# A change to a kernel

A Trainium2 kernel in Tile for eight cores. Each change is traced through the code before it is run; then its result is given, and at the end why.

## The inputs

From the reference program:

~~~python
D_MODEL = 1024
BATCH = 1
SEQ = 1024
DEPTH = 1
D_PLE = 256
RET_HEAD_DIM = 128
RET_WIDTH = D_MODEL // 2
RET_HEADS = RET_WIDTH // RET_HEAD_DIM
RET_CHUNK = 128
RWKV_HEAD_DIM = 64
RWKV_WIDTH = D_MODEL - RET_WIDTH
RWKV_HEADS = RWKV_WIDTH // RWKV_HEAD_DIM
DECAY_LORA = 64
AAA_LORA = 64
GATE_LORA = 128
D_FF = ((8 * D_MODEL + 3 * 256 - 1) // (3 * 256)) * 256
RET_COLS = 4 * RET_WIDTH
RWKV_COLS = 3 * RWKV_WIDTH + DECAY_LORA + AAA_LORA + GATE_LORA
IN_COLS = RET_COLS + RWKV_COLS
NORM_EPS = 1e-6
RET_GN_EPS = 1e-5
RWKV_GN_EPS = 64e-5
kernel_name = "hybrid_retention_rwkv7_parallel_heads"
_first_inputs = setup_float32
_narrow_inputs = setup_float32
~~~

The reference program's inputs, by name, type and shape, before any split over the cores:

~~~text
x: bfloat16 [1, 1024, 1024]
p: bfloat16 [1, 1, 1024, 256]
norm_mix_w: bfloat16 [1, 1024]
w_in: bfloat16 [1, 1024, 3840]
ret_norm_w: bfloat16 [1, 512]
rw_mu: bfloat16 [1, 1792]
rw_w0: bfloat16 [1, 512]
rw_w2: bfloat16 [1, 64, 512]
rw_a0: bfloat16 [1, 512]
rw_a2: bfloat16 [1, 64, 512]
rw_g2: bfloat16 [1, 128, 512]
rw_k_k: bfloat16 [1, 512]
rw_k_a: bfloat16 [1, 512]
rw_r_k: bfloat16 [1, 8, 64]
rw_ln_w: bfloat16 [1, 512]
rw_ln_b: bfloat16 [1, 512]
w_o: bfloat16 [1, 1024, 1024]
norm_ffn_w: bfloat16 [1, 1024]
w_gate: bfloat16 [1, 1024, 2816]
w_up: bfloat16 [1, 1024, 2816]
w_down: bfloat16 [1, 2816, 1024]
norm_ple_w: bfloat16 [1, 1024]
w_ple_gate: bfloat16 [1, 1024, 1024]
w_ple_up: bfloat16 [1, 256, 1024]
final_norm_w: bfloat16 [1024]
~~~

## The kernel

This version passes the check below. Parts that the changes do not touch are left out, as marked.

~~~python
from contextlib import ExitStack
import numpy as np
import ml_dtypes
import concourse.bass as bass
from concourse import mybir
from concourse.libnrt import PhysicalAddress
from concourse.replica_groups import get_dma_mask_from_physical, logical_to_physical_core_id
BF = mybir.dt.bfloat16
F32 = mybir.dt.float32
ALU = mybir.AluOpType
ACT = mybir.ActivationFunctionType
ALL8 = ("core_a", "core_b", "hbm")
GROUPS = [list(range(8))]
LC = 0.5 * float(np.exp(-0.5))
# ... lines 15 to 31 left out
    ident = np.eye(128, dtype=np.float32)
# ... lines 33 to 36 left out
    le = (i[:, None] <= i[None, :]).astype(np.float32)
    gt = (i[:, None] > i[None, :]).astype(np.float32)
    sel1 = np.zeros((128, 64), np.float32)
# ... lines 40 to 47 left out
    pack = np.concatenate([ident, rot, lt, le, gt, sel1, ident64, half, gtc, idc], axis=1).astype(bf)
    pos = np.arange(1024, dtype=np.float64)
    ang = 1.0 / (10000.0 ** np.linspace(0.0, 1.0, 64))
    ph = np.repeat(ang.astype(np.float32), 2)[:, None].astype(np.float64) * pos[None, :]
# ... lines 52 to 58 left out
def kernel(tc, ins, outs):
    nc = tc.nc
    out = outs[0]
    V, S, G, PE, SP = nc.vector, nc.scalar, nc.gpsimd, nc.tensor, nc.sync
    pid = nc.partition_id()
# ... lines 64 to 68 left out
    def mm(o, l, r, start=True, stop=True, skip=False):
        return PE.matmul(o, lhsT=l, rhs=r, start=start, stop=stop, skip_group_check=skip)
    chain = []
    def wdma(o, i, window=2):
# ... lines 73 to 84 left out
    with wpool as wp, pool as kp, ExitStack() as wu_stack, tc.psum_pool(name="ps1", bufs=1) as pp:
        wg = wp.tile([128, 8, 2816], BF, name="wg")
        wo = wp.tile([128, 8, 1024], BF, name="wo")
        pack = kp.tile([128, 898], BF, name="pack")
        xo = kp.tile([128, 1024], BF, name="xo")
        nmr = kp.tile([8, 128], BF, name="nmr")
        vr = kp.tile([25, 128], BF, name="vr")
        vecf = kp.tile([128, 40], F32, name="vecf")
        mixT = [kp.tile([128, 4, 128], BF, name=f"mixT{h}") for h in range(2)]
        up = kp.tile([128, 1024], BF, name="up")
# ... lines 95 to 101 stand in the diff
        lt = pack[:, 256:384]
        le = pack[:, 384:512]
        sel1 = pack[:, 640:704]
        sel0 = pack[:, 704:768]
        half = pack[:, 768:770]
        gtc = pack[:, 770:834]
        idc = pack[:, 834:898]
        SP.dma_start(out=xo[:], in_=ins["x"][0])
        SP.dma_start(out=nmr[:], in_=ins["norm_mix_w"][0].rearrange("(k p) -> k p", p=128))
        SP.dma_start(out=pack[:], in_=pack_d[:, :])
# ... lines 112 to 122 stand in the diff
            rcol = p1.tile([128, 3], F32, name="rcol")
            wa2 = p1.tile([128, 64], BF, name="wa2")
# ... lines 125 to 127 left out
            lnw = p1.tile([128, 64], BF, name="lnw")
            lnb = p1.tile([128, 64], BF, name="lnb")
            rnw = p1.tile([128, 512], BF, name="rnw")
            win = ins["w_in"][0].rearrange("(k p) c -> p k c", p=128)
            V.memset(ones[:], 1.0)
# ... lines 133 to 138 stand in the diff
            def late(o, i):
                d = S.dma_start(out=o, in_=i)
# ... lines 141 to 145 left out
                )
            def twice(n):
# ... lines 148 to 154 stand in the diff
            SP.dma_start(out=twice(2), in_=dup(mu[bass.ds(1024 + pid * 64, 64)].rearrange("(o p) -> o p", o=1)))
            for n, name in ((4, "rw_w0"), (5, "rw_a0"), (6, "rw_k_k"), (7, "rw_k_a")):
# ... lines 157 to 162 left out
            wdma(w4[:, :, 0:64], win[:, :, bass.ds(2048 + pid * 64, 64)])
            wdma(w4[:, :, 64:128], win[:, :, bass.ds(2560 + pid * 64, 64)])
            wdma(w3[:, :, 64:128], win[:, :, bass.ds(3072 + pid * 64, 64)])
            wdma(w3[:, :, 0:64], win[:, :, bass.ds(1024 + pid * 64, 64)])
# ... lines 167 to 173 stand in the diff
            wdma(lnb[:], ins["rw_ln_b"][0:1, :].partition_broadcast(128))
            wdma(rnw[:], ins["ret_norm_w"][0:1, :].partition_broadcast(128))
            wdma(wgate[:], win[:, :, 1536:2048])
            wdma(g2[:], ins["rw_g2"][0])
# ... lines 178 to 183 left out
            wur = ins["w_up"][0].rearrange("(k p) f -> p k f", p=128)
            def wload(dst, src):
                for f0 in range(0, 2816, 512):
                    fn = min(512, 2816 - f0)
                    for k in range(0, 8, 4):
                        wdma(dst[:, k : k + 4, f0 : f0 + fn], src[:, k : k + 4, f0 : f0 + fn])
            wload(wg, wgr)
            wdma(fnw[:], ins["final_norm_w"].rearrange("(o d) -> o d", o=1).partition_broadcast(128))
            if True:
                def bank(n, b, dt=F32, w=512):
                    return pp.tile([128, w], dt, name=n, tag=f"b{b}", bufs=1)
                class Two:
                    def __init__(self, n, b):
                        self.t = [bank(f"{n}_{h}", b + h) for h in range(2)]
                    def __getitem__(self, idx):
                        p, f = idx
# ... lines 200 to 209 stand in the diff
                V.tensor_scalar(xn[:], xo[:], st[:, 2:3], None, op0=ALU.mult)
                pnm = bank("pnm", 1, BF, 40)
                PE.transpose(pnm[:, 0:8], nmr[:], ident[0:8, 0:8])
                V.tensor_copy(vecf[:, 16:24], pnm[:, 0:8])
                pt = bank("ptx", 0, BF, 1024)
                for k in range(8):
                    PE.transpose(pt[:, k * 128 : (k + 1) * 128], xn[:, k * 128 : (k + 1) * 128], ident)
                xnO = p1.tile([128, 8, 128], BF, name="xnO")
                V.tensor_tensor(
                    xnO[:], pt[:].rearrange("p (k t) -> p k t", k=8), vecf[:, 16:24].unsqueeze(2).broadcast_to([128, 8, 128]), op=ALU.mult
# ... lines 220 to 230 stand in the diff
                om = p1.tile([128, 10], F32, name="om")
                V.tensor_scalar(om[:, 0:4], vecf[:, 0:4], -1.0, 1.0, op0=ALU.mult, op1=ALU.add)
                V.tensor_scalar(om[:, 4:6], vecf[:, 4:6], 0.5, None, op0=ALU.mult)
                V.tensor_scalar(om[:, 6:7], vecf[:, 6:7], -1.0, None, op0=ALU.mult)
                V.tensor_scalar(om[:, 7:8], vecf[:, 7:8], 0.5, None, op0=ALU.mult)
# ... lines 236 to 241 stand in the diff
                def fil(n):
                    for _ in range(min(n, len(queue))):
                        queue.pop(0)()
                def proj_one(dst, w, h, k):
                    mm(
                        dst[:].rearrange("p (r t) -> p r t", r=4),
                        w[:, k, 0:128],
                        xnA[:, 1 + 4 * h : 5 + 4 * h, k, :],
                        start=(k == 0),
                        stop=(k == 7),
                    )
                def proj(dst, w, h):
                    for k in range(8):
                        proj_one(dst, w, h, k)
                def wt(n):
                    return p1.tile([128, 512], BF, name=n, tag="s_" + n, bufs=1)
                def c64(n, tag, bufs=2):
                    return p1.tile([128, 8, 64], BF, name=n, tag=tag, bufs=bufs)
                def flat(t):
                    return t[:].rearrange("p c t -> p (c t)")
                def f32(n):
# ... lines 263 to 269 stand in the diff
                kn, sq, at, am, bt, m_, kt, rt, rkk = (wt(n) for n in ("kn", "sq", "at", "am", "bt", "m_", "kt", "rt", "rkk"))
                bb, k2 = am, m_
                ta, Gp, Gi, Gf = (s1(n) for n in ("ta", "Gp", "Gi", "Gf"))
                r_ = p1.tile([128, 512], BF, name="r_")
                k_ = p1.tile([128, 512], BF, name="k_")
                vtok = p1.tile([128, 8, 128], BF, name="vtok")
                Wa = p1.tile([128, 8, 128], BF, name="Wa")
# ... lines 277 to 295 left out
                        rs2 = pm.tile([128, 1024], BF, name="rs" + nm, tag="rp", bufs=5)
# ... lines 297 to 299 left out
                def v_tok():
                    pv = bank("pv", 5, BF, 1024)
                    for c in range(8):
# ... lines 303 to 315 stand in the diff
                    V.tensor_scalar(gdb[:], gd[:], 0.5, 0.5, op0=ALU.mult, op1=ALU.add)
                mats = {}
                def masked(nm, lh, rh, mask):
                    psm = Two("psm" + nm, 6)
                    for c in range(8):
                        H, t0 = where(c)
                        T = slice(t0, t0 + 128)
                        mm(psm[ALLP, c * 128 : (c + 1) * 128], lh[H, T], rh[H, T])
                    dst = p1.tile([128, 8, 128], BF, name=nm + "T", tag="m_" + nm, bufs=1)
                    for g in range(2):
                        G4 = slice(4 * g, 4 * g + 4)
                        mb = mask.unsqueeze(1).broadcast_to([128, 4, 128])
                        if nm == "ak":
                            V.tensor_tensor(dst[:, G4], psm.t[g][:].rearrange("p (c t) -> p c t", c=4), mb, op=ALU.mult)
                        else:
# ... lines 331 to 337 stand in the diff
                    XT12 = c64("XT12", "XT12", 1)
                    G.tensor_copy(XT12[P2], idc[P2].unsqueeze(1).broadcast_to([64, 8, 64]))
                    S.copy(XT12[0:64].rearrange("p c t -> p (c t)"), p21[0:64, :])
                    mats["XT12"] = XT12
                def w_keys():
# ... lines 343 to 356 left out
                def tokens(nm, src):
                    ptt = bank("pt" + nm, 5, BF)
                    for j in range(4):
                        PE.transpose(ptt[:, j * 128 : (j + 1) * 128], src[:, j * 128 : (j + 1) * 128], ident)
                    tk = p1.tile([128, 4, 128], BF, name=nm)
                    S.copy(tk[:].rearrange("p j f -> p (j f)"), ptt[:])
                    mats[nm] = tk
                def where(c):
                    g, j = divmod(c, 4)
                    return slice(64 * g, 64 * g + 64), j * 128
                def block_mm(dst, lh, rh, start=True):
                    for c in range(8):
# ... lines 369 to 388 stand in the diff
                def shift4(s, h):
                    P, H = slice(64 * s, 64 * s + 64), slice(64 * h, 64 * h + 64)
                    hh = (r_, k_)[s]
                    if h == 0:
                        V.tensor_copy(hh[H, 0:1], t4[s][H, 0:1])
                    else:
                        V.scalar_tensor_tensor(hh[H, 0:1], ps4[0][P, 511:512], vecf[P, 0:1], t4[s][H, 0:1], op0=ALU.mult, op1=ALU.add)
                    V.scalar_tensor_tensor(hh[H, 1:512], ps4[h][P, 0:511], vecf[P, 0:1], t4[s][H, 1:512], op0=ALU.mult, op1=ALU.add)
                def lora(h):
# ... lines 398 to 448 stand in the diff
                V.reciprocal(n2[:], n2[:])
                n2c = n2[:].rearrange("p h j -> p (h j)")
                n2b = n2c.unsqueeze(2).broadcast_to([128, 8, 64])
# ... lines 452 to 458 stand in the diff
                        H, t0 = where(c)
# ... lines 460 to 478 stand in the diff
                        B = slice(64 * b, 64 * b + 64)
                        PE.transpose(pxt[B, c * 64 : c * 64 + 64], X[B, c, :], ident[B, B])
                XT = c64("xt0", "XT")
                S.copy(flat(XT), pxt[:])
                for h in range(2):
# ... lines 484 to 490 stand in the diff
                psX, psXT = bank("psX", 2), bank("psXT", 3)
                psT = bank("psT", 4)
                for lev in range(1, 6):
# ... lines 494 to 496 left out
                    if lev < 5:
                        block_mm(psXT, X, XT)
                        XTn = c64(f"xt{lev}", "XT")
                        S.copy(flat(XTn), psXT[:])
                        XT = XTn
# ... lines 502 to 537 stand in the diff
                V.tensor_copy(ph[0:64, 9:10], cmid[64:128, 0:1])
# ... lines 539 to 564 stand in the diff
                yr = p1.tile([128, 8, 64], BF, name="yr", tag="s_Gi", bufs=1)
                rktok = p1.tile([128, 8, 128], BF, name="rktok")
                Rf = p1.tile([128, 8, 64], F32, name="Rf", tag="f", bufs=6)
                Rb = p1.tile([128, 8, 64], BF, name="Rb", tag="s_Gp", bufs=1)
                sm = p1.tile([128, 8, 128], BF, name="sm", tag="m_ak", bufs=1)
                def rope(nm, sc):
# ... lines 571 to 573 left out
                    for h in range(2):
                        T = slice(h * 512, (h + 1) * 512)
# ... lines 576 to 579 left out
                def ret_tokens():
                    pk = bank("pk", 0, BF, 1024)
                    for c in range(8):
                        PE.transpose(pk[:, c * 128 : (c + 1) * 128], qk["k"][:, c * 128 : (c + 1) * 128], ident)
                    S.activation(flat(rktok), pk[:], ACT.Copy, scale=rcol[:, 0:1])
                def ret_update():
                    psU = bank("psU", 4)
                    for c in range(7):
                        mm(psU[:, c * 64 : (c + 1) * 64], rktok[:, c, :], vtok[:, c, 0:64])
                    return psU
                def ret_state(psU, cs):
                    for c in cs:
                        if c == 0:
                            V.tensor_copy(Rf[:, 1, :], psU[:, 0:64])
                        else:
                            V.scalar_tensor_tensor(Rf[:, c + 1, :], Rf[:, c, :], rcol[:, 2:3], psU[:, c * 64 : (c + 1) * 64], op0=ALU.mult, op1=ALU.add)
                def ret_scores():
                    pss = Two("pss", 0)
                    for c in range(8):
                        C = slice(c * 128, (c + 1) * 128)
                        mm(pss[ALLP, C], qk["k"][:, C], qk["q"][:, C])
                    return pss
                def ret_mask(pss, g):
                    G4 = slice(4 * g, 4 * g + 4)
                    V.tensor_tensor(
                        sm[:, G4], pss.t[g][:].rearrange("p (j t) -> p j t", j=4), rmask[:].unsqueeze(1).broadcast_to([128, 4, 128]), op=ALU.mult
                    )
                def ret_out():
                    psR = bank("psR", 5)
                    for c in range(8):
                        O = slice(c * 64, (c + 1) * 64)
                        mm(psR[:, O], sm[:, c, :], vtok[:, c, 0:64], stop=(c == 0))
                        if c > 0:
                            mm(psR[:, O], qk["q"][:, c * 128 : (c + 1) * 128], Rb[:, c, :], start=False)
                    S.activation(flat(yr), psR[:], ACT.Copy, scale=rcol[:, 1:2])
# ... lines 615 to 666 stand in the diff
                def ret_gate_mm():
                    psg = bank("psg", 0)
                    for k in range(8):
                        mm(psg[:], xnO[:, k, :], wgate[:, k, :], start=(k == 0), stop=(k == 7))
                    S.activation(gth[:], psg[:], ACT.Tanh, scale=0.5)
                    return psg
# ... lines 673 to 676 left out
                def rwkv_gate():
                    psg2 = bank("psg2", 5)
                    mm(psg2[:], gdb[:], g2[:])
                    S.copy(gsb[:], psg2[:])
                def ple_up():
# ... lines 682 to 685 left out
                    psu = Two("psu", 0)
                    for h in range(2):
                        for k in range(2):
# ... lines 689 to 696 stand in the diff
                for j in range(4):
                    mm(pn2[:, 2 * j : 2 * j + 2], rkk[:, j * 128 : (j + 1) * 128], rkw[:])
                V.tensor_copy(sb[:], pn2[:, 0:8].rearrange("p (j h) -> p h j", h=2))
# ... lines 700 to 745 stand in the diff
                for n in range(4):
                    bs = p1.tile([128, 6], F32, name=f"br{n}", tag="br", bufs=4)
# ... lines 748 to 762 stand in the diff
                for f in range(8):
                    mm(pxs(f), xo[:, f * 128 : (f + 1) * 128], ident, start=(f % 4 == 0), skip=True)
                def w_out(ks):
# ... lines 766 to 778 stand in the diff
            wdr = ins["w_down"][0].rearrange("(k p) f -> p k f", p=128)
            for k in range(0, 22, 2):
                wdma(wdn[:, k : k + 2], wdr[:, k : k + 2])
# ... lines 782 to 861 left out
            with tc.collective(replica_groups=GROUPS, shared_outs=[wo[:]], sems=1) as cc:
                for arm in tc.SwitchCoreId([mybir.EngineType.Pool]):
# ... lines 864 to 866 left out
                    if rank:
                        mask = get_dma_mask_from_physical(arm.pa.phys, root)
                        cc.remote_dma(wv[:, rank, :], yo[:], remote_sem=cc.sems[0], pid=rpa.pnc, routing_id=rpa.rid, dma_engine_mask=mask)
                    else:
                        cc.wait_entry_barrier(synchronizes=[wo[:]])
# ... lines 872 to 875 left out
                        cc.wait_inc(cc.sems[0], total, acquire=[wo[:]])
            SP.dma_start(out=outv[:, 0, :], in_=yo[:])
            SP.dma_start(out=outv[:, 1:8, :], in_=wv[:, 1:8, :])
~~~

## The check

Each version is built for the chip and then run in the instruction-level simulator with its race detector on. The run must end, and the outputs must be finite and agree with the reference within bounds. A version can fail by a data race, a semaphore race, a deadlock, NaN or inf, wrong values, a read of memory that it has not written, or a refusal by the build. The simulator fills memory that was never written with NaN and refuses most reads of bytes that still belong to an earlier tile. Tile gives a tile its slot at its first write; tiles of one tag take their slots in the order in which the code first writes them, while other ready work may be reordered; a deadlock over slots is found when the kernel is built.

## Change 1, to the kernel above

~~~diff
--- before.py
+++ after.py
@@ -95,7 +95,7 @@
         gsb = kp.tile([128, 512], BF, name="gsb")
         ones = kp.tile([128, 128], BF, name="ones")
         mhalf = kp.tile([128, 8], F32, name="mhalf")
-        eps = kp.tile([128, 2], F32, name="eps")
+        eps = kp.tile([128, 3], F32, name="eps")
         fnw = kp.tile([128, 1024], BF, name="fnw")
         ident = pack[:, 0:128]
         rotm = pack[:, 128:256]
@@ -112,11 +112,12 @@
         mu = ins["rw_mu"][0]
         with tc.sbuf_pool(name="p1", bufs=1) as p1, ExitStack() as pm_stack:
             pm = pm_stack.enter_context(tc.sbuf_pool(name="pm", bufs=1, side="right"))
-            w5 = pm.tile([128, 8, 256], BF, name="w5")
+            w5 = pm.tile([128, 8, 128], BF, name="w5")
             w4 = pm.tile([128, 8, 128], BF, name="w4")
             w3 = pm.tile([128, 8, 128], BF, name="w3")
             wq = pm.tile([128, 8, 128], BF, name="wq")
             wk = pm.tile([128, 8, 128], BF, name="wk")
+            w5g = p1.tile([128, 8, 128], BF, name="w5g")
             wgate = p1.tile([128, 8, 512], BF, name="wgate")
             trig = pm.tile([128, 2048], BF, name="trig")
             rmask = p1.tile([128, 128], BF, name="rmask")
@@ -133,6 +134,7 @@
             V.memset(mhalf[:], -0.5)
             V.memset(eps[:, 0:1], 1e-6)
             V.memset(eps[:, 1:2], 64e-5)
+            V.memset(eps[:, 2:3], 1e-5)
             sq0 = pm.tile([128, 1024], BF, name="sq0", tag="e2", bufs=4)
             st = p1.tile([128, 8], F32, name="st")
             sqi = S.activation(sq0[:], xo[:], ACT.Square, accum_out=st[:, 0:1])
@@ -148,7 +150,7 @@
                 return vr[n : n + 1, :].rearrange("o (h f) -> o h f", h=2)
             def dup(v):
                 return v.unsqueeze(1).broadcast_to([1, 2, 64])
-            wdma(w5[:, :, 0:128], win[:, :, 3584:3712])
+            wdma(w5[:], win[:, :, 3584:3712])
             SP.dma_start(out=vr[1:2, :], in_=mu[1536:1664].rearrange("(o p) -> o p", o=1))
             SP.dma_start(out=vr[3:4, :], in_=mu[1664:1792].rearrange("(o p) -> o p", o=1))
             SP.dma_start(out=twice(0), in_=mu[0:1024].rearrange("(o s w) -> o s w", o=1, s=2)[:, :, bass.ds(pid * 64, 64)])
@@ -167,7 +169,7 @@
             wdma(wq[:], win[:, :, bass.ds((pid // 2) * 128, 128)])
             wdma(wk[:], win[:, :, bass.ds(512 + (pid // 2) * 128, 128)])
             wdma(trig[:], trig_d[:, :])
-            wdma(w5[:, :, 128:256], win[:, :, 3712:3840])
+            wdma(w5g[:], win[:, :, 3712:3840])
             wdma(rmask[:], rmask_d[bass.ds(pid // 2, 1), :, :].rearrange("o p f -> (o p) f"))
             wdma(rcol[:], rcol_d[bass.ds(pid // 2, 1), :, :].rearrange("o p f -> (o p) f"))
             wdma(lnw[:], ins["rw_ln_w"][0:1, :].partition_broadcast(128))
@@ -200,10 +202,6 @@
                         h = f.start // 512
                         return self.t[h][p, f.start - 512 * h : f.stop - 512 * h]
                 ALLP = slice(0, 128)
-                def warm(n):
-                    pwm = bank("pwm", 7)
-                    for _ in range(n):
-                        mm(pwm[:], ident, pack[:, 128:640])
                 V.tensor_scalar(st[:, 1:2], st[:, 0:1], 1.0 / 1024, 1e-6, op0=ALU.mult, op1=ALU.add)
                 G.tensor_tensor(st[:, 2:3], st[:, 1:2], mhalf[:, 0:1], op=ALU.pow)
                 xn = pm.tile([128, 1024], BF, name="xn", tag="e2", bufs=4)
@@ -220,11 +218,19 @@
                 )
                 xnA = pm.tile([128, 9, 8, 128], BF, name="xnA")
                 V.memset(xnA[:, 0, :, :], 0.0)
-                with tc.collective(replica_groups=GROUPS, shared_outs=[xnA[:, 1:9]], sems=1) as cc:
+                lrA = pm.tile([128, 9, 128], BF, name="lrA")
+                V.memset(lrA[:, 0, :], 0.0)
+                lrO = p1.tile([128, 128], BF, name="lrO")
+                plr = bank("plr", 2, F32, 128)
+                for k in range(8):
+                    mm(plr[:], w5[:, k, 0:128], xnO[:, k, :], start=(k == 0), stop=(k == 7))
+                S.copy(lrO[:], plr[:])
+                with tc.collective(replica_groups=GROUPS, shared_outs=[xnA[:, 1:9], lrA[:, 1:9]], sems=2) as cc:
                     inc = cc.remote_dma_broadcast_einops(xnA[:, 1:9], xnO[:], remote_sem=cc.sems[0], repeat="R p k t -> S p R k t")
+                    inc2 = cc.remote_dma_broadcast_einops(lrA[:, 1:9], lrO[:], remote_sem=cc.sems[1], repeat="R p t -> S p R t")
                     cc.wait_inc(cc.sems[0], inc, acquire=[xnA[:, 1:9]])
-                warm(26)
-                pvr = bank("pvr", 2, BF, 40)
+                    cc.wait_inc(cc.sems[1], inc2, acquire=[lrA[:, 1:9]])
+                pvr = bank("pvr", 3, BF, 40)
                 PE.transpose(pvr[:, 0:25], vr[:], ident[0:25, 0:25])
                 V.tensor_copy(vecf[:, 0:9], pvr[:, 0:9])
                 V.tensor_copy(vecf[:, 24:40], pvr[:, 9:25])
@@ -236,6 +242,8 @@
                 V.tensor_scalar(om[:, 8:9], vecf[:, 7:8], -0.5, 1.0, op0=ALU.mult, op1=ALU.add)
                 rkw = p1.tile([128, 2], BF, name="rkw")
                 V.tensor_scalar(rkw[:], half, vecf[:, 8:9], None, op0=ALU.mult)
+                prevc = p1.tile([128, 8], BF, name="prevc")
+                V.tensor_copy(prevc[:].unsqueeze(1), xnA[:, bass.ds(pid, 1), :, 127])
                 manual = ExitStack()
                 manual.enter_context(tc.manual_schedule(engines={mybir.EngineType.PE, mybir.EngineType.Activation, mybir.EngineType.DVE}))
                 queue = []
@@ -263,7 +271,7 @@
                     return p1.tile([128, 512], F32, name=n, tag="f", bufs=6)
                 def s1(n):
                     return p1.tile([128, 512], BF, name=n, tag="s_" + n, bufs=1)
-                t5 = pm.tile([128, 1024], F32, name="t5", tag="t3", bufs=1)
+                t5 = pm.tile([128, 1024], BF, name="t5", tag="e2", bufs=4)
                 h5 = pm.tile([128, 1024], BF, name="h5", tag="e2", bufs=4)
                 t3 = pm.tile([128, 1024], F32, name="t3", tag="t3", bufs=1)
                 vT = pm.tile([128, 1024], BF, name="vT", tag="e2", bufs=4)
@@ -303,13 +311,11 @@
                         PE.transpose(pv[:, c * 128 : (c + 1) * 128], vT[:, c * 128 : (c + 1) * 128], ident)
                     S.copy(flat(vtok), pv[:])
                 def gd_gate():
-                    prevc = p1.tile([128, 8], BF, name="prevc")
-                    V.tensor_copy(prevc[:].unsqueeze(1), xnA[:, bass.ds(pid, 1), :, 127])
                     psd = bank("psd", 4, F32, 132)
                     for k in range(8):
-                        mm(psd[:, 1:129], w5[:, k, 128:256], xnO[:, k, :], start=(k == 0), stop=(k == 7))
+                        mm(psd[:, 1:129], w5g[:, k, :], xnO[:, k, :], start=(k == 0), stop=(k == 7))
                     for k in range(8):
-                        mm(psd[:, 0:1], w5[:, k, 128:256], prevc[:, k : k + 1], start=(k == 0), stop=(k == 7))
+                        mm(psd[:, 0:1], w5g[:, k, :], prevc[:, k : k + 1], start=(k == 0), stop=(k == 7))
                     S.activation(gd[:], psd[:, 1:129], ACT.Copy, scale=om[:, 3:4])
                     V.scalar_tensor_tensor(gd[:], psd[:, 0:128], vecf[:, 3:4], gd[:], op0=ALU.mult, op1=ALU.add)
                     S.activation(gd[:], gd[:], ACT.Tanh, scale=0.5)
@@ -331,7 +337,7 @@
                             S.copy(dst[:, G4].rearrange("p c t -> p (c t)"), psm.t[g][:])
                             G.tensor_tensor(dst[:, G4], dst[:, G4], mb, op=ALU.mult)
                     mats[nm] = dst
-                def low_block():
+                def low_block(X21):
                     p21 = bank("p21", 5, BF)
                     for c in range(8):
                         PE.transpose(p21[0:64, c * 64 : c * 64 + 64], X21[P2, c, :], ident[P2, P2])
@@ -369,20 +375,16 @@
                         for b in range(2):
                             B = slice(64 * b, 64 * b + 64)
                             mm(dst[B, c * 64 : c * 64 + 64], lh[B, c, :], rh[B, c, :], start=start, skip=not start)
-                ps5 = [bank(f"ps5{h}", h) for h in range(2)]
                 ps4 = [bank(f"ps4{h}", 2 + h) for h in range(2)]
                 t4 = [f32("t4r"), f32("t4k")]
-                def shift5(h):
-                    C = slice(h * 512, (h + 1) * 512)
-                    S.activation(t5[:, C], ps5[h][:], ACT.Copy, scale=om[:, 1:2])
-                    if h == 0:
-                        V.tensor_copy(h5[:, 0:1], t5[:, 0:1])
-                    else:
-                        V.scalar_tensor_tensor(h5[:, 512:513], ps5[0][:, 511:512], vecf[:, 1:2], t5[:, 512:513], op0=ALU.mult, op1=ALU.add)
-                    V.scalar_tensor_tensor(
-                        h5[:, h * 512 + 1 : h * 512 + 512], ps5[h][:, 0:511], vecf[:, 1:2], t5[:, h * 512 + 1 : h * 512 + 512], op0=ALU.mult, op1=ALU.add
-                    )
-                    S.activation(h5[0:64, C], h5[0:64, C], ACT.Tanh)
+                lrf = lrA[:].rearrange("p r t -> p (r t)")
+                def shift5():
+                    V.tensor_scalar(t5[:], lrf[:, 128:1152], om[:, 1:2], None, op0=ALU.mult)
+                    V.tensor_scalar(h5[:], lrf[:, 127:1151], vecf[:, 1:2], None, op0=ALU.mult)
+                    V.tensor_tensor(h5[:], h5[:], t5[:], op=ALU.add)
+                    for h in range(2):
+                        C = slice(h * 512, (h + 1) * 512)
+                        S.activation(h5[0:64, C], h5[0:64, C], ACT.Tanh)
                 def scale4(s, h):
                     P, H = slice(64 * s, 64 * s + 64), slice(64 * h, 64 * h + 64)
                     S.activation(t4[s][H, :], ps4[h][P, :], ACT.Copy, scale=om[P, 0:1])
@@ -398,51 +400,46 @@
                     H = slice(64 * h, 64 * h + 64)
                     mm(psz[H, :], wa2[0:64, :], h5[0:64, h * 512 : (h + 1) * 512])
                     mm(psa[H, :], wa2[64:128, :], h5[64:128, h * 512 : (h + 1) * 512])
-                proj(ps5[0], w5, 0)
-                proj(ps5[1], w5, 1)
-                shift5(0)
-                proj(ps4[0], w4, 0)
-                shift5(1)
-                scale4(1, 0)
-                shift4(1, 0)
+                shift5()
                 psz = bank("psz", 4)
                 psa = bank("psa", 5)
-                for k in range(8):
-                    if k == 3:
-                        lora(0)
-                        lora(1)
-                    proj_one(ps4[1], w4, 1, k)
+                proj(ps4[0], w4, 0)
+                lora(0)
+                lora(1)
+                proj(ps4[1], w4, 1)
                 thz = f32("thz")
                 S.activation(thz[:], psz[:], ACT.Tanh, scale=0.5, bias=om[:, 4:5])
                 S.activation(ta[:], psa[:], ACT.Tanh, scale=0.5, bias=om[:, 5:6])
                 gcum, gc, ngp = f32("gcum"), f32("gc"), f32("ngp")
                 gv = gcum[:].rearrange("p (j t) -> p j t", j=4)
                 cmid = p1.tile([128, 5], F32, name="cmid")
+                scale4(1, 0)
                 V.tensor_tensor_scan(gcum[:], thz[:], onesf[:].broadcast_to([128, 512]), 0.0, op0=ALU.add, op1=ALU.add)
                 V.tensor_copy(cmid[:, 0:4].unsqueeze(2), gv[:, :, 63:64])
                 V.tensor_tensor(gc[:].rearrange("p (j t) -> p j t", j=4), gv, cmid[:, 0:4].unsqueeze(2).broadcast_to([128, 4, 128]), op=ALU.subtract)
+                V.scalar_tensor_tensor(ngp[:], thz[:], 1.0, gc[:], op0=ALU.add, op1=ALU.subtract)
+                shift4(1, 0)
                 scale4(1, 1)
-                scale4(0, 0)
+                S.activation(Gi[:], gc[:], ACT.Exp, scale=LC)
+                S.activation(Gp[:], ngp[:], ACT.Exp, scale=LC)
                 shift4(1, 1)
-                S.activation(Gi[:], gc[:], ACT.Exp, scale=LC)
-                V.scalar_tensor_tensor(ngp[:], thz[:], 1.0, gc[:], op0=ALU.add, op1=ALU.subtract)
-                S.activation(Gp[:], ngp[:], ACT.Exp, scale=LC)
+                G.tensor_scalar(am[:], ta[:], -0.5, -0.5, op0=ALU.mult, op1=ALU.add)
                 S.activation(sq[:], k_[:], ACT.Square, scale=om[:, 6:7])
-                scale4(0, 1)
-                G.tensor_scalar(am[:], ta[:], -0.5, -0.5, op0=ALU.mult, op1=ALU.add)
                 V.tensor_scalar(kn[:], k_[:], om[:, 6:7], None, op0=ALU.mult)
                 V.tensor_tensor(bb[:], kn[:], am[:], op=ALU.mult)
                 V.tensor_tensor(bt[:], bb[:], Gi[:], op=ALU.mult)
                 V.tensor_tensor(at[:], kn[:], Gp[:], op=ALU.mult)
-                shift4(0, 0)
-                shift4(0, 1)
-                V.tensor_scalar(m_[:], ta[:], om[:, 7:8], om[:, 8:9], op0=ALU.mult, op1=ALU.add)
-                V.tensor_tensor(k2[:], k_[:], m_[:], op=ALU.mult)
+                scale4(0, 0)
+                scale4(0, 1)
                 S.activation(Gf[:], gc[:], ACT.Exp, scale=-LC)
                 ps3 = [bank(f"ps3{h}", 6 + h) for h in range(2)]
                 for h in range(2):
                     proj(ps3[h], w3, h)
-                pn = bank("pn", 0, F32, 16)
+                k_items = [lambda h=h, k=k: q_proj("k", wk, h, k) for h in range(2) for k in range(8)]
+                q_items = [lambda h=h, k=k: q_proj("q", wq, h, k) for h in range(2) for k in range(8)]
+                queue += k_items + q_items
+                fil(3)
+                pn = bank("pn", 1, F32, 16)
                 for j in range(4):
                     mm(pn[:, 2 * j : 2 * j + 2], sq[:, j * 128 : (j + 1) * 128], half)
                 V.tensor_scalar(n2[:], pn[:, 0:8].rearrange("p (j h) -> p h j", h=2), 1e-24, None, op0=ALU.max)
@@ -452,7 +449,6 @@
                 V.tensor_tensor(M2[:], gtc.unsqueeze(1).broadcast_to([128, 8, 64]), n2b, op=ALU.mult)
                 P2 = slice(64, 128)
                 X = c64("x0", "X")
-                X21 = c64("X21", "X21", 1)
                 psx = [bank(f"psx{g}", 4 + g) for g in range(2)]
                 for g in range(2):
                     for c in range(4 * g, 4 * g + 4):
@@ -460,19 +456,10 @@
                         for b in range(2):
                             T = slice(t0 + 64 * b, t0 + 64 * b + 64)
                             mm(psx[g][64 * b : 64 * b + 64, (c % 4) * 64 : (c % 4) * 64 + 64], at[H, T], bt[H, T])
-                    for c in range(4 * g, 4 * g + 4):
-                        H, t0 = where(c)
-                        mm(psx[g][P2, 256 + (c % 4) * 64 : 320 + (c % 4) * 64], at[H, t0 + 64 : t0 + 128], bt[H, t0 : t0 + 64])
                 for g in range(2):
                     G4 = slice(4 * g, 4 * g + 4)
                     V.tensor_tensor(X[:, G4], psx[g][:, 0:256].rearrange("p (c t) -> p c t", c=4), M2[:, G4], op=ALU.mult)
-                for g in range(2):
-                    G4 = slice(4 * g, 4 * g + 4)
-                    V.tensor_tensor(X21[P2, G4], psx[g][P2, 256:512].rearrange("p (c t) -> p c t", c=4), n2b[P2, G4], op=ALU.mult)
-                k_items = [lambda h=h, k=k: q_proj("k", wk, h, k) for h in range(2) for k in range(8)]
-                q_items = [lambda h=h, k=k: q_proj("q", wq, h, k) for h in range(2) for k in range(8)]
-                queue += k_items + q_items
-                fil(5)
+                fil(8)
                 pxt = bank("pxt", 5, BF)
                 for c in range(8):
                     for b in range(2):
@@ -484,7 +471,8 @@
                     C = slice(h * 512, h * 512 + 512)
                     S.activation(t3[64:128, C], ps3[h][64:128, :], ACT.Copy, scale=om[64:128, 2:3])
                     S.copy(vT[0:64, C], ps3[h][0:64, :])
-                V.tensor_tensor(kt[:], k2[:], Gi[:], op=ALU.mult)
+                V.tensor_scalar(m_[:], ta[:], om[:, 7:8], om[:, 8:9], op0=ALU.mult, op1=ALU.add)
+                V.tensor_tensor(k2[:], k_[:], m_[:], op=ALU.mult)
                 TT = c64("tt0", "TT")
                 V.tensor_tensor(TT[:], XT[:], idc.unsqueeze(1).broadcast_to([128, 8, 64]), op=ALU.add)
                 fil(3)
@@ -502,36 +490,47 @@
                     X = Xn
                     if lev == 1:
                         mm(psT[:], ident, flat(TT), skip=True)
+                        fil(2)
+                        V.tensor_tensor(kt[:], k2[:], Gi[:], op=ALU.mult)
+                        shift4(0, 0)
+                        w_keys()
+                    elif lev == 2:
                         fil(3)
                         V.tensor_copy(vT[P2, 0:1], t3[P2, 0:1])
                         V.scalar_tensor_tensor(vT[P2, 512:513], ps3[0][P2, 511:512], vecf[P2, 2:3], t3[P2, 512:513], op0=ALU.mult, op1=ALU.add)
                         for h in range(2):
                             C = slice(h * 512 + 1, h * 512 + 512)
                             V.scalar_tensor_tensor(vT[P2, C], ps3[h][P2, 0:511], vecf[P2, 2:3], t3[P2, C], op0=ALU.mult, op1=ALU.add)
-                        w_keys()
-                    elif lev == 2:
-                        fil(3)
                         masked("ak", kt, at, lt)
                     elif lev == 3:
+                        fil(2)
                         v_tok()
-                        fil(4)
+                        fil(3)
+                        shift4(0, 1)
                     elif lev == 4:
-                        low_block()
-                        fil(3)
+                        X21 = c64("X21", "X21", 1)
+                        ps21 = [bank(f"ps21{g}", 6 + g, F32, 256) for g in range(2)]
+                        for c in range(8):
+                            H, t0 = where(c)
+                            mm(ps21[c // 4][P2, (c % 4) * 64 : (c % 4) * 64 + 64], at[H, t0 + 64 : t0 + 128], bt[H, t0 : t0 + 64])
+                        for g in range(2):
+                            G4 = slice(4 * g, 4 * g + 4)
+                            V.tensor_tensor(X21[P2, G4], ps21[g][P2, :].rearrange("p (c t) -> p c t", c=4), n2b[P2, G4], op=ALU.mult)
+                        fil(2)
                         w_values()
+                        fil(2)
                     else:
                         V.tensor_tensor(rt[:], r_[:], Gf[:], op=ALU.mult)
                         G.tensor_tensor(rkk[:], r_[:], k2[:], op=ALU.mult)
+                        low_block(X21)
                         masked("rb", bt, rt, le)
                         fil(3)
                     block_mm(psT, X, TT, start=False)
                     TT = c64(f"tt{lev}", "TT")
                     (V.tensor_copy if lev % 2 else S.copy)(flat(TT), psT[:])
                 tokens("bk", bt)
-                masked("rk", kt, rt, le)
-                tokens("kk", kt)
                 XT12 = mats["XT12"]
-                rbT, rkT, btok, ktok = mats["rb"], mats["rk"], mats["bk"], mats["kk"]
+                rbT, btok = mats["rb"], mats["bk"]
                 ph = p1.tile([64, 12], F32, name="ph")
                 V.tensor_tensor(ph[0:64, 0:3], cmid[0:64, 1:4], cmid[0:64, 0:3], op=ALU.subtract)
                 V.tensor_tensor(ph[0:64, 8:9], gcum[0:64, 511:512], cmid[0:64, 3:4], op=ALU.subtract)
@@ -539,26 +538,6 @@
                 V.tensor_tensor(ph[0:64, 3:4], ph[0:64, 8:9], ph[0:64, 9:10], op=ALU.add)
                 V.tensor_tensor(ph[0:64, 4:7], cmid[64:128, 1:4], cmid[64:128, 0:3], op=ALU.subtract)
                 S.activation(ph[0:64, 0:7], ph[0:64, 0:7], ACT.Exp, scale=-LC)
-                W = Wa
-                R2 = p1.tile([128, 8, 128], BF, name="R2")
-                L1, L2 = slice(0, 64), slice(64, 128)
-                pw = Two("pw", 2)
-                def split_copy(dst, src, P):
-                    V.tensor_copy(dst[P, 0:4, :].rearrange("p c f -> p (c f)"), src[P, 0:512])
-                    S.copy(dst[P, 4:8, :].rearrange("p c f -> p (c f)"), src[P, 512:1024])
-                for c in range(8):
-                    mm(pw[L1, c * 128 : (c + 1) * 128], TT[L1, c, :], W[L1, c, :])
-                split_copy(W, pw, L1)
-                fil(3)
-                pw2 = Two("pw2", 6)
-                for c in range(8):
-                    mm(pw2[L2, c * 128 : (c + 1) * 128], XT12[:, c, :], W[:, c, :])
-                split_copy(R2, pw2, L2)
-                fil(4)
-                for c in range(8):
-                    mm(pw[L2, c * 128 : (c + 1) * 128], TT[L2, c, :], R2[L2, c, :])
-                split_copy(W, pw, L2)
-                fil(len(queue))
                 qk = {}
                 wu_box = []
                 yra = p1.tile([128, 8, 64], BF, name="yra")
@@ -615,52 +594,6 @@
                     with tc.collective(replica_groups=GROUPS, shared_outs=[yra[:]], sems=1) as cc:
                         inc = cc.remote_dma_broadcast_einops(yra[:], yr[:], remote_sem=cc.sems[0], rearrange="R p S f -> S p R f")
                         cc.wait_inc(cc.sems[0], inc, acquire=[yra[:]])
-                HT = p1.tile([64, 8, 128], BF, name="HT")
-                MT = p1.tile([64, 8, 64], BF, name="MT", tag="s_Gf", bufs=1)
-                psM = bank("psM", 5)
-                for c in range(8):
-                    g, j = divmod(c, 4)
-                    mm(psM[0:64, c * 64 : (c + 1) * 64], W[:, c, 0:64], btok[:, j, 64 * g : 64 * g + 64], stop=False)
-                    mm(psM[0:64, c * 64 : (c + 1) * 64], sel0, sel0, start=False)
-                V.tensor_copy(MT[:].rearrange("p c f -> p (c f)"), psM[0:64, :])
-                psS, psY = bank("psS", 2), bank("psY", 3)
-                for c in range(8):
-                    g, j = divmod(c, 4)
-                    O = slice(c * 64, (c + 1) * 64)
-                    mm(psS[0:64, O], btok[:, j, 64 * g : 64 * g + 64], W[:, c, 64:128], start=(c == 0), skip=True)
-                    mm(psS[0:64, O], ktok[:, j, 64 * g : 64 * g + 64], vtok[:, c, 64:128], start=False, skip=True)
-                psH = Two("psH", 6)
-                for g in range(2):
-                    mm(psH.t[g][0:64, :], sel1 if g else sel0, rt[:], skip=True)
-                    for c in range(4 * g, 4 * g + 4):
-                        mm(psH[L1, c * 128 : (c + 1) * 128], W[:, c, 0:64], rbT[:, c, :], start=False, skip=True)
-                    S.copy(HT[:, 4 * g : 4 * g + 4, :].rearrange("p j t -> p (j t)"), psH.t[g][0:64, :])
-                for c in range(8):
-                    O = slice(c * 64, (c + 1) * 64)
-                    mm(psY[:, O], rbT[:, c, :], W[:, c, 64:128], start=(c == 0), skip=True)
-                    mm(psY[:, O], rkT[:, c, :], vtok[:, c, 64:128], start=False, skip=True)
-                mv = p1.tile([128, 8, 2], F32, name="mv")
-                ysb = p1.tile([128, 8, 64], BF, name="ysb", tag="s_am", bufs=1)
-                rs = p1.tile([128, 8], F32, name="rs")
-                def stats(c):
-                    bs = p1.tile([128, 6], F32, name=f"bs{c}", tag="bs", bufs=4)
-                    V.bn_stats(bs[:], psY[:, c * 64 : (c + 1) * 64])
-                    V.bn_aggr(mv[:, c, :], bs[:])
-                def normalise(g):
-                    Q = slice(4 * g, 4 * g + 4)
-                    S.activation(rs[:, Q], mv[:, Q, 1], ACT.Sqrt, bias=eps[:, 1:2])
-                    V.reciprocal(rs[:, Q], rs[:, Q])
-                    for c in range(4 * g, 4 * g + 4):
-                        V.tensor_scalar(ysb[:, c, :], psY[:, c * 64 : (c + 1) * 64], mv[:, c, 0:1], rs[:, c : c + 1], op0=ALU.subtract, op1=ALU.mult)
-                    V.tensor_tensor(ysb[:, Q], ysb[:, Q], lnw[:].unsqueeze(1).broadcast_to([128, 4, 64]), op=ALU.mult)
-                    V.tensor_tensor(ysb[:, Q], ysb[:, Q], bv[:, Q], op=ALU.add)
-                def step(c):
-                    O = slice(c * 64, (c + 1) * 64)
-                    Sc = p1.tile([64, 64], BF, name=f"S{c}", tag="Sc", bufs=3)
-                    V.tensor_scalar(Sc[:], psS[0:64, (c - 1) * 64 : c * 64], ph[0:64, c - 1 : c], None, op0=ALU.mult)
-                    if c < 7:
-                        mm(psS[0:64, O], MT[:, c, :], Sc[:], start=False, skip=True)
-                    mm(psY[:, O], HT[:, c, :], Sc[:], start=False, skip=True)
                 gw = p1.tile([128, 512], BF, name="gw", tag="s_sq", bufs=1)
                 gth = p1.tile([128, 512], BF, name="gth", tag="s_kn", bufs=1)
                 pT = p1.tile([128, 256], BF, name="pT")
@@ -689,8 +622,83 @@
                             mm(psu.t[h][:], pT[:, k * 128 : (k + 1) * 128], wpu[:, k, h * 512 : (h + 1) * 512], start=(k == 0), stop=(k == 1))
                     for h in range(2):
                         S.copy(up[:, h * 512 : h * 512 + 512], psu.t[h][:])
-                gd_gate()
+                W = Wa
+                R2 = p1.tile([128, 8, 128], BF, name="R2", tag="m_ak", bufs=1)
+                L1, L2 = slice(0, 64), slice(64, 128)
+                pw = Two("pw", 2)
+                def split_copy(dst, src, P):
+                    V.tensor_copy(dst[P, 0:4, :].rearrange("p c f -> p (c f)"), src[P, 0:512])
+                    S.copy(dst[P, 4:8, :].rearrange("p c f -> p (c f)"), src[P, 512:1024])
+                for c in range(8):
+                    mm(pw[L1, c * 128 : (c + 1) * 128], TT[L1, c, :], W[L1, c, :])
+                split_copy(W, pw, L1)
+                masked("rk", kt, rt, le)
+                rkT = mats["rk"]
                 rope("k", 128.0**-0.5)
+                pw2 = Two("pw2", 6)
+                for c in range(8):
+                    mm(pw2[L2, c * 128 : (c + 1) * 128], XT12[:, c, :], W[:, c, :])
+                split_copy(R2, pw2, L2)
+                fil(len(queue))
+                tokens("kk", kt)
+                ktok = mats["kk"]
+                for c in range(8):
+                    mm(pw[L2, c * 128 : (c + 1) * 128], TT[L2, c, :], R2[L2, c, :])
+                split_copy(W, pw, L2)
+                rope("q", 1.0)
+                pm_stack.close()
+                wup = wu_stack.enter_context(tc.sbuf_pool(name="wupool", bufs=1, side="right", reuse_waits="tile"))
+                wu = wup.tile([128, 8, 2816], BF, name="wu")
+                wload(wu, wur)
+                wu_box.append(wu)
+                HT = p1.tile([64, 8, 128], BF, name="HT")
+                MT = p1.tile([64, 8, 64], BF, name="MT", tag="s_Gf", bufs=1)
+                psM = bank("psM", 5)
+                for c in range(8):
+                    g, j = divmod(c, 4)
+                    mm(psM[0:64, c * 64 : (c + 1) * 64], W[:, c, 0:64], btok[:, j, 64 * g : 64 * g + 64], stop=False)
+                    mm(psM[0:64, c * 64 : (c + 1) * 64], sel0, sel0, start=False)
+                V.tensor_copy(MT[:].rearrange("p c f -> p (c f)"), psM[0:64, :])
+                psS, psY = bank("psS", 2), bank("psY", 3)
+                for c in range(8):
+                    g, j = divmod(c, 4)
+                    O = slice(c * 64, (c + 1) * 64)
+                    mm(psS[0:64, O], btok[:, j, 64 * g : 64 * g + 64], W[:, c, 64:128], start=(c == 0), skip=True)
+                    mm(psS[0:64, O], ktok[:, j, 64 * g : 64 * g + 64], vtok[:, c, 64:128], start=False, skip=True)
+                psH = Two("psH", 6)
+                for g in range(2):
+                    mm(psH.t[g][0:64, :], sel1 if g else sel0, rt[:], skip=True)
+                    for c in range(4 * g, 4 * g + 4):
+                        mm(psH[L1, c * 128 : (c + 1) * 128], W[:, c, 0:64], rbT[:, c, :], start=False, skip=True)
+                S.copy(HT[:, 0:4, :].rearrange("p j t -> p (j t)"), psH.t[0][0:64, :])
+                ret_tokens()
+                S.copy(HT[:, 4:8, :].rearrange("p j t -> p (j t)"), psH.t[1][0:64, :])
+                for c in range(8):
+                    O = slice(c * 64, (c + 1) * 64)
+                    mm(psY[:, O], rbT[:, c, :], W[:, c, 64:128], start=(c == 0), skip=True)
+                    mm(psY[:, O], rkT[:, c, :], vtok[:, c, 64:128], start=False, skip=True)
+                mv = p1.tile([128, 8, 2], F32, name="mv")
+                ysb = p1.tile([128, 8, 64], BF, name="ysb", tag="s_am", bufs=1)
+                rs = p1.tile([128, 8], F32, name="rs")
+                def stats(c):
+                    bs = p1.tile([128, 6], F32, name=f"bs{c}", tag="bs", bufs=4)
+                    V.bn_stats(bs[:], psY[:, c * 64 : (c + 1) * 64])
+                    V.bn_aggr(mv[:, c, :], bs[:])
+                def normalise(g):
+                    Q = slice(4 * g, 4 * g + 4)
+                    S.activation(rs[:, Q], mv[:, Q, 1], ACT.Sqrt, bias=eps[:, 1:2])
+                    V.reciprocal(rs[:, Q], rs[:, Q])
+                    for c in range(4 * g, 4 * g + 4):
+                        V.tensor_scalar(ysb[:, c, :], psY[:, c * 64 : (c + 1) * 64], mv[:, c, 0:1], rs[:, c : c + 1], op0=ALU.subtract, op1=ALU.mult)
+                    V.tensor_tensor(ysb[:, Q], ysb[:, Q], lnw[:].unsqueeze(1).broadcast_to([128, 4, 64]), op=ALU.mult)
+                    V.tensor_tensor(ysb[:, Q], ysb[:, Q], bv[:, Q], op=ALU.add)
+                def step(c):
+                    O = slice(c * 64, (c + 1) * 64)
+                    Sc = p1.tile([64, 64], BF, name=f"S{c}", tag="Sc", bufs=3)
+                    V.tensor_scalar(Sc[:], psS[0:64, (c - 1) * 64 : c * 64], ph[0:64, c - 1 : c], None, op0=ALU.mult)
+                    if c < 7:
+                        mm(psS[0:64, O], MT[:, c, :], Sc[:], start=False, skip=True)
+                    mm(psY[:, O], HT[:, c, :], Sc[:], start=False, skip=True)
                 step(1)
                 pn2 = bank("pn2", 5, F32, 16)
                 sb = p1.tile([128, 2, 4], F32, name="sb")
@@ -700,46 +708,40 @@
                 bv = p1.tile([128, 8, 64], BF, name="bv", tag="s_ta", bufs=1)
                 G.tensor_tensor(bv[:], vtok[:, :, 64:128], sb[:].rearrange("p h j -> p (h j)").unsqueeze(2).broadcast_to([128, 8, 64]), op=ALU.mult)
                 G.tensor_tensor(bv[:], bv[:], lnb[:].unsqueeze(1).broadcast_to([128, 8, 64]), op=ALU.add)
+                psU = ret_update()
+                step(2)
                 stats(0)
-                step(2)
-                rope("q", 1.0)
-                pm_stack.close()
-                wup = wu_stack.enter_context(tc.sbuf_pool(name="wupool", bufs=1, side="right", reuse_waits="tile"))
-                wu = wup.tile([128, 8, 2816], BF, name="wu")
-                wload(wu, wur)
-                wu_box.append(wu)
+                ret_state(psU, range(0, 2))
+                pss = ret_scores()
+                step(3)
                 stats(1)
-                step(3)
-                ret_tokens()
+                ret_state(psU, range(2, 4))
+                step(4)
+                ret_mask(pss, 0)
                 stats(2)
-                step(4)
+                step(5)
                 stats(3)
-                pss = ret_scores()
-                psU = ret_update()
-                step(5)
-                ret_mask(pss, 0)
-                ret_state(psU, range(0, 3))
+                ret_state(psU, range(4, 7))
+                S.copy(Rb[:, 1:8, :], Rf[:, 1:8, :])
+                psg = ret_gate_mm()
                 step(6)
                 ret_mask(pss, 1)
-                ret_state(psU, range(3, 7))
-                S.copy(Rb[:, 1:8, :], Rf[:, 1:8, :])
+                stats(4)
                 step(7)
-                stats(4)
+                ret_out()
                 stats(5)
                 stats(6)
                 stats(7)
-                psg = ret_gate_mm()
+                gd_gate()
                 ret_gate(psg)
-                ret_out()
                 normalise(0)
                 normalise(1)
-                rwkv_gate()
-                ple_up()
-                manual.close()
                 yw = p1.tile([128, 8, 64], BF, name="yw", tag="s_m_", bufs=1)
                 with tc.collective(replica_groups=GROUPS, shared_outs=[yw[:]], sems=1) as cc:
                     inc = cc.remote_dma_broadcast_einops(yw[:], ysb[:], remote_sem=cc.sems[0], rearrange="R p S f -> S p R f")
                     cc.wait_inc(cc.sems[0], inc, acquire=[yw[:]])
+                rwkv_gate()
+                ple_up()
                 yv = yra[:].rearrange("p (n e) f -> p n (e f)", n=4)
                 mr = p1.tile([128, 512], BF, name="mr", tag="s_kt", bufs=1)
                 mvr = p1.tile([128, 4, 2], F32, name="mvr")
@@ -748,15 +750,15 @@
                     V.bn_stats(bs[:], yv[:, n, :])
                     V.bn_aggr(mvr[:, n, :], bs[:])
                 rsr = p1.tile([128, 4], F32, name="rsr")
-                V.tensor_scalar(rsr[:], mvr[:, :, 1], 1e-5, None, op0=ALU.add)
-                G.tensor_tensor(rsr[:], rsr[:], mhalf[:, 0:4], op=ALU.pow)
+                S.activation(rsr[:], mvr[:, :, 1], ACT.Sqrt, bias=eps[:, 2:3])
+                V.reciprocal(rsr[:], rsr[:])
                 for n in range(4):
                     V.tensor_scalar(mr[:, n * 128 : (n + 1) * 128], yv[:, n, :], mvr[:, n, 0:1], rsr[:, n : n + 1], op0=ALU.subtract, op1=ALU.mult)
                 V.tensor_tensor(mr[:], mr[:], gw[:], op=ALU.mult)
                 pmr = bank("pmr", 5, BF)
                 for n in range(4):
                     PE.transpose(pmr[:, n * 128 : (n + 1) * 128], mr[:, n * 128 : (n + 1) * 128], ident)
-                V.tensor_copy(mixT[0][:].rearrange("p n t -> p (n t)"), pmr[:])
+                S.copy(mixT[0][:].rearrange("p n t -> p (n t)"), pmr[:])
                 px = [bank(f"px{b}", 6 + b) for b in range(2)]
                 def pxs(f):
                     return px[f // 4][:, (f % 4) * 128 : (f % 4) * 128 + 128]
@@ -766,13 +768,15 @@
                     for k in ks:
                         for f in range(8):
                             mm(pxs(f), wo[:, k, f * 128 : (f + 1) * 128], mixT[k // 4][:, k % 4, :], start=False, skip=True)
-                w_out(range(4))
+                w_out(range(2))
                 mw = p1.tile([128, 512], BF, name="mw", tag="s_bt", bufs=1)
                 V.tensor_tensor(mw[:], yw[:].rearrange("p r f -> p (r f)"), gsb[:], op=ALU.mult)
                 pmw = bank("pmw", 4, BF)
                 for n in range(4):
                     PE.transpose(pmw[:, n * 128 : (n + 1) * 128], mw[:, n * 128 : (n + 1) * 128], ident)
                 V.tensor_copy(mixT[1][:].rearrange("p n t -> p (n t)"), pmw[:])
+                w_out(range(2, 4))
+                manual.close()
         with tc.sbuf_pool(name="p2", bufs=1, reuse_waits="tile") as p2:
             wdn = p2.tile([128, 22, 1024], BF, name="wdn")
             wpg = p2.tile([128, 8, 1024], BF, name="wpg")
~~~

### Trace

1. The hunks in order.
 - `eps` grows to [128, 3]. `w5` shrinks to 128 columns, and `w5g` is new in `p1`.
 - `eps[:, 2:3]` gets a memset. The two weight loads are retargeted.
 - `warm` (bank 7) goes.
 - `lrA`, `lrO` and `plr` (bank 2) are new. The collective gets a second broadcast and a second semaphore. `pvr` moves from bank 2 to bank 3.
 - `prevc` is hoisted. `t5` becomes BF in tag `e2`. `gd_gate` reads `w5g`. `low_block` takes `X21`.
 - `ps5` (banks 0, 1) goes, and `shift5` reads `lrA`. The `scale4`/`shift4` calls are spread out, with `shift4(0, 0)` and `shift4(0, 1)` moved into the level loop.
 - `pn` moves to bank 1. `X21` gets `ps21` in banks 6 and 7. `kt` and `m_` move.
 - The W/R2 block and the state block move later. `R2` takes tag `m_ak`. The steps are re-interleaved.
 - `rsr` uses Sqrt. One copy moves to S. `w_out` is split. `manual.close()` moves to the end.

2. Is `eps[:, 2:3]` written before use? `V.memset(eps[:, 2:3], 1e-5)` stands near the top, and `S.activation(rsr[:], mvr[:, :, 1], ACT.Sqrt, bias=eps[:, 2:3])` is far below it. The tile has 3 columns, so the index is in range. Sqrt followed by `V.reciprocal` gives the value that pow -0.5 gave.

3. Weights. `wdma(w5[:], win[:, :, 3584:3712])` is 128 columns wide, as is `w5g` from 3712:3840. The readers `w5[:, k, 0:128]` and `w5g[:, k, :]` match these shapes.

4. Does the low-rank shift keep its values? `lrA` is [128, 9, 128], flat 1152. Block 0 is set by `V.memset(lrA[:, 0, :], 0.0)`, and blocks 1 to 8 come from the eight ranks.
 - Current token: columns 128..1151. Previous token: 127..1150.
 - Token 0 reads column 127, which is zero. Token 512 reads column 639, which is token 511. Token 1023 reads column 1150.
 - The sum is (scale `om[:, 1:2]`) + (scale `vecf[:, 1:2]`), the same two factors as the removed `shift5`, with one more bf16 rounding.
 - Both operands are SBUF and start at partition 0.

5. The collective. `cc.sems[0]` is waited with `inc` and `cc.sems[1]` with `inc2`, so each stream has its own semaphore. The acquires cover `xnA[:, 1:9]` and `lrA[:, 1:9]`. `lrO` is written by `S.copy(lrO[:], plr[:])` ahead of its send. `prevc` reads `xnA` after the acquire. No printed line lets one increment meet the other's wait.

6. Tag `e2`, 4 slots. The printed first writes are `sq0`, `xn`, `t5`, `h5`, `vT`. The fifth needs `sq0`'s slot, and `sq0` is only the output of the Square. Any `e2` user among the left-out lines is not visible.

7. Tag `f`, 6 slots. First writes now come as `thz`, `t4k`, `gcum`, `gc`, `ngp`, `t4r`. That is six, with `Rf` seventh, at `ret_state` after `step(2)`. By then the readers of `thz` and `t4k` are behind it in order, which leaves slots free.

8. PSUM banks. `bank` gives every tile of one bank the tag `b{b}` with `bufs=1`, so a new tile's first write must wait until every access of the previous tile is done. Early order:
 - b2: `plr`, then `ps4[0]`.
 - b3: `pvr`, then `ps4[1]`.
 - b4 and b5: `psz`/`psa`, then `psx[0]`/`psx[1]`, with `pxt` next on b5.
 - `psz` and `psa` end with the two Tanh reads, before `psx`.
 - `pn` on b1 follows three filler items; the bank that `q_proj` uses is in left-out lines.

9. How long do `ps4[0]` and `ps4[1]` live? Their readers are `scale4` and `shift4`. The reads in `shift4(s, h)` are `ps4[h][P, 0:511]` and, for h = 1, also `ps4[0][P, 511:512]`. So `shift4(0, 0)` reads b2 and `shift4(0, 1)` reads b2 and b3. Before the change both stood ahead of the level loop. Now `shift4(0, 0)` stands in the `lev == 1` arm, and `shift4(0, 1)` in the `lev == 3` arm after `v_tok()`.

10. Does anything take b2 or b3 in between? `psX, psXT = bank("psX", 2), bank("psXT", 3)` is unchanged. In trip lev = 1 the condition `if lev < 5` holds, so `block_mm(psXT, X, XT)` makes the first write of `psXT`. That write needs b3, which `ps4[1]` holds until `shift4(0, 1)` of trip 3 has read it. `psX` presumably asks for b2 likewise, but its writing lines are left out. The b3 case alone is printed in full.

11. Can `shift4(0, 1)` run early and free the bank? Its data, `t4r` and `ps4`, are ready after `scale4(0, 1)`. However, `tc.manual_schedule(engines={PE, Activation, DVE})` is entered before this point and closed only after `w_out(range(2, 4))`. The name and set indicate that the V, S and PE streams follow the written order, so DVE must first pass the instructions above it.
 - One is the trip 1 copy `V.tensor_copy(flat(TT), psT[:])` (lev % 2 = 1).
 - It reads `psT` after `block_mm(psT, X, TT, start=False)`, which PE issues after `block_mm(psXT, X, XT)` of the same trip.

12. The cycle, edge by edge. PE `block_mm(psXT)` at lev 1 waits for b3. Bank 3 waits for DVE `shift4(0, 1)` at lev 3. DVE reaches that only after the lev 1 `TT` copy. That copy waits for PE `block_mm(psT)` at lev 1, which stands behind PE `block_mm(psXT)`. A second path closes it too: `masked("ak", kt, at, lt)` at lev 2 has a V multiply on PE products issued later than that write. No semaphore or other engine breaks the ring. It is a slot deadlock that the build finds.

13. Remaining places.
 - `ps3` in b6/b7 now lives to lev 2. `masked("ak")` claims b6/b7 after those V reads, and `ps21` comes at lev 4, so the printed users are in order. `w_keys()` at lev 1 now precedes the `ps3` reads, but its banks are left out.
 - `R2` in tag `m_ak` has its last read in the second `pw` round, before `ret_mask` writes `sm`.
 - `m_`/`k2` are written before `kt` and `rkk`. `ta`'s last read precedes `bv`.
 - `gd_gate` takes b4 after `ret_state(psU, range(4, 7))`, the last `psU` read. `rwkv_gate` follows the write of `gd`.
 - `X21` is now passed to `low_block` after its write at lev 4.

14. Weighing. The values and semaphores followed above close. The moved `shift4(0, 1)` extends `ps4[1]` past the first write of `psXT` in the same single-slot bank, with PE and DVE held in order. That holds on every schedule and is met when the slots are assigned, before any simulation. The forecast is a deadlock at build. The residual doubt is how strictly the manual schedule holds DVE's written order.

Verdict before the run: it deadlocks (chance of passing: 5 in 100).

### Result

The version deadlocked.

~~~text
concourse.bass_interp.DeadlockException: Deadlock detected!
Tile psX_441 (needed by I-444, InstMatmult from kernel.py::70) is waiting for a slot of tag 'b2' of pool 'ps1' (bufs=1); all of that tag's slots are held by ps40_290.
If the tiles on a line above must be live at the same time, raise bufs= for their tag or give some of them another tag.
Core 0, ins I-445, InstMatmult from kernel.py::70 deadlocked waiting for instruction I-444, InstMatmult from kernel.py::70 to start in instruction I-445
Core 0, ins I-446, InstMatmult from kernel.py::70 deadlocked waiting for instruction I-444, InstMatmult from kernel.py::70 to start in instruction I-446
~~~

## Trying a fix

Steps 9 to 12 found it. I-444 first writes `psX_441` on `b2`, which `ps40_290` holds for both moved shifts; step 10 presumed this b2 case. I-445 and I-446 queue behind I-444. Likely alike: `rope("k")` stands before the filler that closes the last `q` projection, so that moves too.

~~~diff
--- before.py
+++ after.py
@@ -477,4 +477,6 @@
                 V.tensor_tensor(TT[:], XT[:], idc.unsqueeze(1).broadcast_to([128, 8, 64]), op=ALU.add)
                 fil(3)
+                shift4(0, 0)
+                shift4(0, 1)
                 psX, psXT = bank("psX", 2), bank("psXT", 3)
                 psT = bank("psT", 4)
@@ -493,5 +495,4 @@
                         fil(2)
                         V.tensor_tensor(kt[:], k2[:], Gi[:], op=ALU.mult)
-                        shift4(0, 0)
                         w_keys()
                     elif lev == 2:
@@ -507,5 +508,4 @@
                         v_tok()
                         fil(3)
-                        shift4(0, 1)
                     elif lev == 4:
                         X21 = c64("X21", "X21", 1)
@@ -635,4 +635,5 @@
                 masked("rk", kt, rt, le)
                 rkT = mats["rk"]
+                fil(len(queue))
                 rope("k", 128.0**-0.5)
                 pw2 = Two("pw2", 6)
@@ -640,5 +641,4 @@
                     mm(pw2[L2, c * 128 : (c + 1) * 128], XT12[:, c, :], W[:, c, :])
                 split_copy(R2, pw2, L2)
-                fil(len(queue))
                 tokens("kk", kt)
                 ktok = mats["kk"]
~~~

Both shifts now precede the first writes of `psX` and `psXT`; their inputs come from `scale4(0, 0)` and `scale4(0, 1)`, issued earlier, so b2 and b3 drain without help from the loop. Draining the queue before `rope("k")` adds no dependence on it. No tile is added. The main doubt is `w_keys()`: its banks are left out, and if it uses b6 or b7 it meets `ps3`, last read at level 2. The printed order otherwise closes. Chance of passing: 77 in 100.

The patched version passed the check.

The run confirms that the patch cures the deadlock and shows none behind it; the patched version was not run on a chip. It gives up the spreading of `shift4(0, 0)` and `shift4(0, 1)` over the levels and the late place of `fil(len(queue))`, and keeps the rest of the change. The earlier `fil(len(queue))` rests on a guess at the left-out lines of `rope` and `q_proj`; no run tested it alone, so its need is not proven.

## Why change 1 failed

The rule that decides is in `bank`: one tag per bank with `bufs=1`, so a bank changes tiles only after the last read of the old one, here the one-column read of `ps4[0]` in `shift4(0, 1)`. Before the change both calls stood ahead of the level loop, so DVE could finish them without any product of the loop.

On a chip. The build stops while the instructions are being ordered, so no program exists and nothing reaches a chip.

The trace in hindsight. The forecast was right, and steps 9 to 12 decided it: `shift4` moved into the level loop keeps the `ps4` banks from the loop's own tiles.

Step 14 blamed "extends `ps4[1]` past the first write of `psXT`" as what is met; the message reports the other bank. Step 9 had already counted `shift4(0, 1)` as a reader of b2, so that ring was within reach. Step 10 left `psX` as "presumably", since its writing lines are left out; the message settles that.

Steps 11 and 14 took the strictness of `tc.manual_schedule` from its name; the deadlock bears it out. Step 13 left the banks of `w_keys()` open, and the pass of the patched version, which keeps that call ahead of the `ps3` reads, shows no deadlock there.

Step 4 miscounted with "one more bf16 rounding": the new path rounds to bf16 at `lrO`, at `t5` and at the first write of `h5` before the sum, where the removed `shift5` rounded only at `h5`. That has no part in the deadlock, and the patched version, which keeps this path, stays within the bounds.

To carry over. When reads of a PSUM tile are moved later under a fixed engine order, list every read of that tile, one-column reads included. Then check whether a new tile of the same single-slot tag is first written before the last of them. Such a write only waits if the reads can finish without it; it deadlocks when the reading engine must first pass an instruction that needs that write, or something that the writing engine issues after it.
